# A change to a kernel

A Trainium2 kernel in raw Bass. Each change is traced through the code before it is run; then its result is given, and at the end why.

## The inputs

From the reference program:

~~~python
D_MODEL = 1024
BATCH = 1
SEQ = 2048
DEPTH = 1
D_MIX = D_MODEL
HG_HEADS = 4
HG_DK = 64
HG_DV = 64
HG_WIDTH = HG_HEADS * HG_DV
HG_CHUNK = 64
POOL_WINDOWS = (2, 4, 8, 16)
POOL_GROUPS = len(POOL_WINDOWS)
POOL_GDIM = 64
POOL_WIDTH = POOL_GROUPS * POOL_GDIM
ATT_HEADS = 8
ATT_KV_HEADS = 2
ATT_HDIM = 64
ATT_WIDTH = ATT_HEADS * ATT_HDIM
WINDOW = 128
ATT_BLOCK = WINDOW
D_FF = 2816
CONV_WIDTH = 3
EPS = 1e-6
IN_COLS = (HG_HEADS * HG_DK, HG_HEADS * HG_DK, HG_WIDTH, HG_WIDTH, POOL_WIDTH,
           ATT_WIDTH, ATT_KV_HEADS * ATT_HDIM, ATT_KV_HEADS * ATT_HDIM)
IN_SPLITS = tuple(int(s) for s in np.cumsum(IN_COLS)[:-1])
D_IN = sum(IN_COLS)
kernel_name = 'hymba_style_hybrid_block'
_drawn_inputs = setup_inputs
def setup_inputs(seed: int = 0) -> dict:
    key = jax.random.key(seed)
    ks = jax.random.split(key, 20)
    def nrm(k, shape, scale):
        return jax.random.normal(k, shape, jnp.float32) * scale
    return {
        'x': nrm(ks[0], (BATCH, SEQ, D_MODEL), 1.0),
        'c': nrm(ks[1], (BATCH, D_MODEL), 1.0),
        'w_ada': nrm(ks[2], (DEPTH, D_MODEL, 6 * D_MODEL), D_MODEL ** -0.5),
        'b_ada': nrm(ks[3], (DEPTH, 6 * D_MODEL), 0.01),
        'g_pre_mix': 1.0 + nrm(ks[4], (DEPTH, D_MODEL), 0.1),
        'g_post_mix': 1.0 + nrm(ks[5], (DEPTH, D_MODEL), 0.1),
        'w_in': nrm(ks[6], (DEPTH, D_MODEL, D_IN), D_MODEL ** -0.5),
        'hg_lb_logits': nrm(ks[7], (DEPTH, HG_HEADS * HG_DK), 1.0),
        'hg_norm': 1.0 + nrm(ks[8], (DEPTH, HG_DV), 0.1),
        'pool_w': nrm(ks[9], (DEPTH, POOL_GROUPS, POOL_GDIM, POOL_GDIM), POOL_GDIM ** -0.5),
        'pool_scale': 1.0 + nrm(ks[10], (DEPTH, POOL_WIDTH), 0.1),
        'attn_sinks': nrm(ks[11], (DEPTH, ATT_HEADS), 1.0),
        'w_out': nrm(ks[12], (DEPTH, D_MIX, D_MODEL), D_MIX ** -0.5),
        'g_pre_ffn': 1.0 + nrm(ks[13], (DEPTH, D_MODEL), 0.1),
        'g_post_ffn': 1.0 + nrm(ks[14], (DEPTH, D_MODEL), 0.1),
        'w_up': nrm(ks[15], (DEPTH, D_MODEL, 2 * D_FF), D_MODEL ** -0.5),
        'conv_w': nrm(ks[16], (DEPTH, CONV_WIDTH, 2 * D_FF), CONV_WIDTH ** -0.5),
        'conv_b': nrm(ks[17], (DEPTH, 2 * D_FF), 0.01),
        'w_down': nrm(ks[18], (DEPTH, D_FF, D_MODEL), D_FF ** -0.5),
    }
def setup_inputs(seed=0):
    import zlib
    import numpy as np
    out = dict(_drawn_inputs(seed))
    spreads = {}
    factors = {'b_ada': 3.644, 'attn_sinks': 8.0, 'conv_b': 8.0}
    for name, (base, spread) in spreads.items():
        noise = np.random.default_rng([zlib.crc32(name.encode()), seed]).standard_normal(out[name].shape)
        drawn = base * np.exp(spread * noise) if base else spread * noise
        out[name] = jnp.asarray(drawn.astype(out[name].dtype))
    for name, factor in factors.items():
        out[name] = (out[name] * factor).astype(out[name].dtype)
    return out
~~~

## The kernel

This version passes the check below. Parts that the changes do not touch are left out, as marked.

~~~python
import concourse.bass as bass
from concourse import mybir
from contextlib import ExitStack
P = 128
D = 1024
S = 2048
BT = 512
NB = S // BT
TT = BT // P
KD = D // P
DIN = 2048
FF = 2816
# ... lines 13 to 22 left out
UK = 8
RING = 4
IN_PAIRS = (2, 0, 4, 14, 6, 10, 12, 8)
U_IN, U_OUT = 16, 8
OFF_OUT = U_IN
OUT_K = ((4, 5), (6, 7), (0, 1), (2, 3))
NS = (2, 2, 2, 2, 3)
NF = len(NS)
LG = NF - 1
ST0 = tuple(sum(NS[:f]) for f in range(NF))
STEPS = sum(NS)
PRODUCTS = ("A11 B11", "A12 B21", "S1 T1", "S2 T2", "S4 B22", "S3 T3", "A22 T4")
# ... lines 35 to 81 stand in the diff
ADA_SETS = 6 * D // 512
# ... lines 83 to 88 left out
FILL = {0: (13, 4, 8), 1: (14, 0, 2), 2: (14, 2, 5), 3: (14, 5, 8), 4: (15, 0, 2), 5: (15, 2, 4), 6: (15, 4, 6), 7: (15, 6, 8)}
# ... lines 90 to 96 stand in the diff
    def __call__(self, ins):
        self.n += 1
        ins.then_inc(self.sem, 1)
        self.eng.wait_ge(self.sem, self.base + self.n)
def hymba_block(nc, x, c, w_ada, b_ada, g_pre_mix, g_post_mix, w_in, hg_norm, pool_w, pool_scale,
# ... lines 102 to 111 left out
    w_in_d = w_in.rearrange("l (k p) n -> p (l k) n", p=P)
# ... lines 113 to 119 stand in the diff
            return at.enter_context(nc.sbuf_tensor(name, shape, dt))
        def sem(name):
            return ctx.enter_context(nc.semaphore(name))
# ... lines 123 to 128 left out
        raw = sb("raw", [P, 2, UK, 256])
        slot_at = lambda v: wt[:, v, :, :, :] if v < RING else wt_more[:, v - RING, :, :, :]
        wh, wl = (lambda v: slot_at(v)[:, 0, :, :]), (lambda v: slot_at(v)[:, 1, :, :])
# ... lines 132 to 135 left out
        T32 = sb("T32", [P, 2, BT])
# ... lines 137 to 174 left out
        XN = sb("XN", [P, TT, D], fp32, nrm)
# ... lines 176 to 193 left out
        A = mb("A", [P, TT, HH, CH])
# ... lines 195 to 224 left out
        Y = fb("Y", [P, TT, D])
# ... lines 226 to 252 left out
        ps = ctx.enter_context(nc.psum_tensor("ps", [P, 8, 512], fp32))
        names = """ada0 ada1 ada2 ada3 ada4 ada5 ada6 ada7 ada8 ada9 ada_taken ada_col ident_ready params2 mod_read ab_ready next_loaded next_sq next_r raw0 raw1 w_hi w_lo unit_done ada_mm params const_ready stage_tr stage_taken cact_ready dg_ready
          g_mm g_taken x_loaded out_stored prep_r xn_ready prep_tr t32_ready t32_hi xn_high y_read t32_split acc_taken softplus logk k_ready qk_ready
          b_ready q_softplus q_sub q_exp q_ready bexp qe_ready kdd kdexp kd_ready lev_sub lev_exp z_ready level_mm level_taken
# ... lines 257 to 276 stand in the diff
            def rows(dst, p0, src, n):
                sp.dma_start(stage[p0:p0 + n, dst, :], src.rearrange("l (r q) -> (l r) q", q=P)).then_inc(s["params"], 16)
            def load(slot, src, kt):
                sp.dma_start(raw[:, slot, 0:kt, :], src).then_inc(s[f"raw{slot}"], 16)
            def load_ada(e, h):
                slot, _ = ada_use(e, h)
# ... lines 283 to 310 left out
                             pool_w[0, a:4 - a:3 - 2 * a, :, :].rearrange("g c d -> c g d")).then_inc(s["params2"], 16)
# ... lines 312 to 336 stand in the diff
                sp.dma_start(XR[:], x_d[ds(b * BT, BT), :].rearrange("(t p) d -> p t d", p=P))\
# ... lines 338 to 350 left out
            def first_block():
# ... lines 352 to 399 left out
                sp.wait_ge(s["prep_tr"], 16)
                for r in range(4):
# ... lines 402 to 415 stand in the diff
                        if 0 < f < LG and i == 0 and u == 3:
                            for r in range(4):
# ... lines 418 to 449 stand in the diff
# ... lines 450 to 454 left out
        def _(pool):
# ... lines 456 to 500 left out
            def low(n):
# ... lines 502 to 534 stand in the diff
# ... lines 535 to 540 left out
            def ada_rows(e):
                for h in range(2):
                    slot, use = ada_use(e, h)
# ... lines 544 to 568 left out
            def gate_rows(i):
                pe.wait_ge(s["dg_ready"], i + 1)
# ... lines 571 to 583 stand in the diff
                    mm(ps[:, bank, :], w, hTl[:, k, :], start=False, stop=False)
                    ins = mm(ps[:, bank, :], wl(slot)[:, k, :], hTh[:, k, :], start=False, stop=(k == KD - 1))
# ... lines 586 to 727 left out
                def tokens_g():
                    pe.wait_ge(s["acc_taken"], eb_ + 10)
                    token_major((5, 6), [two_tiles(UT, 0, g) for g in range(2)])
                for u in range(2 if first else 0, 6):
# ... lines 732 to 741 stand in the diff
# ... lines 742 to 903 left out
                for k in range(4, KD):
# ... lines 905 to 922 stand in the diff
                            pe.wait_ge(s["t32_ready"], tb + (4 + k + 1))
                            pe.wait_ge(s["acc_taken"], eb_ + (E_IN + k - 3))
# ... lines 925 to 929 left out
                def up_tile(n, k):
                    slot = slot_of(b, n)
                    mm(ps[:, 0, :], wh(slot)[:, k, :], hTh[:, k, :], start=(k == 0), stop=False)
                    mm(ps[:, 0, :], wl(slot)[:, k, :], hTh[:, k, :], start=False, stop=False)
                    pe.wait_ge(s["t32_split"], tb + (4 + k + 1))
# ... lines 935 to 942 stand in the diff
                            pe.wait_ge(s["t32_ready"], tb + 12)
                        elif q == 2:
                            pe.wait_ge(s["acc_taken"], eb_ + (E_IN + 4 * (ST0[f] + 1) + 2 + t + 1))
                        else:
                            name, count = evac(b, *((f - 1, 6), (f - 1, 1), None, (f, 0), (f, 2), (f, 3), (f, 5))[q], t)
                            pe.wait_ge(s[name], count)
                        tok = slice(t * P, t * P + P)
                        bank = BANK[q] + t
                        for k in range(2):
                            pe.wait_ge(s["p_ready"], b * (2 * STEPS) + (2 * (ST0[f] + k) + (1 if LEFT[q] < 3 else 2)))
                            h, l = pTh[:, k, LEFT[q], tok], pTl[:, k, LEFT[q], tok]
                            w_hi_, w_lo_ = (flat3(w(slot_of(b, n)))[:, k * 512:k * 512 + 512] for w in (wh, wl))
                            mm(ps[:, bank, :], h, w_hi_, start=(k == 0 and q < 3), stop=False, skip_group_check=True)
                            mm(ps[:, bank, :], l, w_hi_, start=False, stop=False, skip_group_check=True)
                            ins = mm(ps[:, bank, :], h, w_lo_, start=False, stop=(k == 1), skip_group_check=True)
                        if t == 0:
                            ins.then_inc(s["dn_tile"], 1)
                    ins.then_inc(s["unit_done"], 1)
                def hidden(k, t):
                    return tuple(y[:].rearrange("p i j n -> p (i j n)")[:, k * BT + t * P:k * BT + t * P + P] for y in (pTh, pTl))
# ... lines 963 to 973 stand in the diff
                                transposed(k, 4 + k % 4, range(TT)).then_inc(s["prep_tr"], 1)
                        free = None
                        weights(n)
                        if u < 4:
                            pe.wait_ge(s["p_ready"], b * (2 * STEPS) + (2 * ST0[LG] + DN_K[i][-1] + 1))
                            if u == 0:
# ... lines 980 to 986 stand in the diff
                            last_down_units()
# ... lines 988 to 994 stand in the diff
                        for i, n in enumerate(units):
                            for j, k in enumerate(DN_K[2 + i]):
                                h, l = hidden(k, t)
                                w_hi_, w_lo_ = (flat3(w(slot_of(b, n)))[:, j * 512:j * 512 + 512] for w in (wh, wl))
# ... lines 999 to 1007 left out
# ... lines 1008 to 1015 stand in the diff
# ... lines 1016 to 1021 left out
        def _(act):
# ... lines 1023 to 1052 left out
            for k in range(KD):
# ... lines 1054 to 1062 left out
                if k >= 2:
                    act.wait_ge(s["t32_split"], k - 1)
                act.activation(T32[:, k % 2, :], ps[:, 4 + k % 4, :], ACT.Identity, scale=AB[:, 0, 0, k:k + 1],
# ... lines 1066 to 1088 stand in the diff
                        i = ADA_AFTER[u] - ADA_PRE
                        act.wait_ge(s["ada_col"], ADA_PRE + i + 1)
                        act.activation(MOD[:, 16 + 4 * i:20 + 4 * i], ps[:, ADA_BANK, 0:4], ACT.Copy).then_inc(s["mod_read"], 1)
# ... lines 1092 to 1316 left out
                for u in (2, 3):
                    refill(OFF_OUT + U_OUT + u)
                def up_step(f, i):
# ... lines 1320 to 1330 stand in the diff
                    take_up(0)
# ... lines 1332 to 1340 left out
# ... lines 1341 to 1367 stand in the diff
# ... lines 1368 to 1374 left out
                for f in range(NF):
                    for i in range(NS[f]):
# ... lines 1377 to 1388 stand in the diff
                        step(act.activation(cv[:, t, :], Y[:, t, 0:512], ACT.Square, accum_out=oh[:, 0, t:t + 1]))
# ... lines 1390 to 1405 left out
        def _(dve):
            V = nc.vector
            tt, ts, stt = V.tensor_tensor, V.tensor_scalar, V.scalar_tensor_tensor
            pre_ = Steps(dve, s["dve_up"])
# ... lines 1410 to 1477 left out
# ... lines 1478 to 1483 stand in the diff
                    dve.wait_ge(s["prep_r"], b * TT + t + 1)
                    if t == TT - 1:
                        ts(XN[:, t, 0:P], ident[:], rs[:, 2, t:t + 1], None, ALU.mult).then_inc(s["xn_ready"], 1)
# ... lines 1487 to 1489 left out
                def split(q, k):
                    dve.wait_ge(s["t32_ready"], tb + (q + 1))
                    V.tensor_copy(hTh[:, k, :], T32[:, q % 2, :]).then_inc(s["t32_hi"], 1)
                    dve.wait_ge(s["t32_hi"], b * 20 + (q + 1))
                    tt(hTl[:, k, :], T32[:, q % 2, :], hTh[:, k, :].bitcast(fp32), ALU.subtract)\
                        .then_inc(s["t32_split"], 1)
# ... lines 1496 to 1687 left out
                n_pre = pre_.n
                def tile_done(ph, n, t):
# ... lines 1690 to 1696 stand in the diff
# ... lines 1697 to 1712 left out
# ... lines 1713 to 1745 stand in the diff
                            if last:
                                dve.wait_ge(s["y_added"], sums_ + (4 * n + t + 1))
                                step(tt(XN[:, t, n * 512:n * 512 + 512], y, G[:, 1, n * 512:n * 512 + 512], ALU.mult))
                                if n and t:
                                    finished(t - 1, slice(0, D))
                def up_step(f, i):
                    st_ = ST0[f] + i
# ... lines 1753 to 1770 left out
                    def token_half_sums():
# ... lines 1772 to 1775 left out
                        up(tt(s2, s1, a11, ALU.subtract))
                        tt(s4, a12, s2, ALU.subtract).then_inc(s["sums_ready"], 1)
# ... lines 1778 to 1790 stand in the diff
# ... lines 1791 to 1794 left out
                    if f == LG and i == 2 and not last:
                        dve.wait_ge(s["next_r"], b + 2)
                        for t in range(TT):
                            ts(XN[:, t, :], XN[:, t, :], rs[:, 0, t:t + 1], None, ALU.mult).then_inc(s["xn_ready"], 1)
                    conv(2)
# ... lines 1800 to 1813 stand in the diff
# ... lines 1814 to 1841 left out
~~~

## The check

Each version is built for the chip and then run in the instruction-level simulator with its race detector on. The run must end, and the outputs must be finite and agree with the reference within bounds. A version can fail by a data race, a semaphore race, a deadlock, NaN or inf, wrong values, a read of memory that it has not written, or a refusal by the build. The simulator fills memory that was never written with NaN and refuses most reads of bytes that still belong to an earlier tile.

## Change 1, to the kernel above

~~~diff
--- before.py
+++ after.py
@@ -35,47 +35,78 @@
 LEFT = (0, 2, 3, 4, 6, 5, 1)
 BANK = (4, 6, 2, 4, 2, 4, 4)
 DEST = ((2, 0), (2, 0), (0, 1), (2, 1), (2, 1), (0, 1), (0, 0))
-RAW_OF = (0, 1, 4, 0, 3, 2, 1)
-T_TURN = {2: 1, 5: 2, 3: 3, 6: 4}
+FINAL = {(2, 0): 1, (2, 1): 4, (0, 1): 5, (0, 0): 6}
+SUM_AT = {2: 0, 3: 3, 5: 2, 6: 1}
+SUM_TURN = {2: 1, 5: 2, 3: 3, 6: 4}
+SUMS = tuple(sorted(SUM_AT))
+QUARTER_OF = (0, 1, None, 4)
 COPIES, ADDS = (0, 2, 3, 6), (1, 4, 5)
-Y_SUMS = 2 * len(ADDS) + (LG - 1) * 14
-Y_ADDS = Y_SUMS + 8
-FINAL = {(2, 0): 1, (2, 1): 4, (0, 1): 5, (0, 0): 6}
 DN_K = ((0, 1), (2,), (3, 4), (5,))
-def sequence():
-    up, down, n = {}, {}, U_IN + U_OUT
-    for f in range(NF):
-        for i in range(NS[f]):
-            for u in range(4):
-                up[f, i, u], n = n, n + 1
-                if f and i == 0 and u == 1:
-                    down[f - 1] = n
-                    n += 7
-    down[LG] = n
-    return up, down, n + 8
-UP_UNIT, DN_UNIT, UNITS = sequence()
-assert UNITS % RING == 0
-UP_OF = {n: key for key, n in UP_UNIT.items()}
-DN_OF = {DN_UNIT[f] + q: (f, q) for f in range(LG) for q in range(7)}
+class Plan:
+    def __init__(self, per_group):
+        self.up, self.down, n = {}, {}, U_IN + U_OUT
+        for f in range(NF):
+            for i in range(NS[f]):
+                for u in range(4):
+                    self.up[f, i, u], n = n, n + 1
+                    if f and i == 0 and u == 1:
+                        self.down[f - 1] = n
+                        n += per_group
+        self.down[LG] = n
+        self.units = n + 8
+        self.up_of = {n: key for key, n in self.up.items()}
+        self.dn_of = {self.down[f] + q: (f, q) for f in range(LG) for q in range(per_group)}
+    def width(self, n):
+        return 512 * len(DN_K[(n - self.down[LG]) % 4]) if n >= self.down[LG] else 1024
+FIRST, REST = Plan(4), Plan(7)
+assert FIRST.units % RING == 0
+def row_of(n):
+    if n < U_IN + U_OUT:
+        return n
+    if n in FIRST.up_of:
+        return REST.up[FIRST.up_of[n]]
+    if n in FIRST.dn_of:
+        f, r = FIRST.dn_of[n]
+        return None if QUARTER_OF[r] is None else REST.down[f] + QUARTER_OF[r]
+    return REST.down[LG] + n - FIRST.down[LG]
+def kept(n):
+    return sum(row_of(m) is not None for m in range(n % RING, n + 1, RING))
 def pair_of(n):
-    if n in UP_OF:
-        f, i, u = UP_OF[n]
+    if n in FIRST.up_of:
+        f, i, u = FIRST.up_of[n]
         return (U_IN + U_OUT) // 2 + 2 * (ST0[f] + i) + u // 2, u % 2
-    if n >= DN_UNIT[LG]:
-        v = n - DN_UNIT[LG]
+    if n >= FIRST.down[LG]:
+        v = n - FIRST.down[LG]
         return (U_IN + U_OUT) // 2 + 2 * STEPS + v // 2, v % 2
     return n // 2, n % 2
-def width(n):
-    return 512 * len(DN_K[(n - DN_UNIT[LG]) % 4]) if n >= DN_UNIT[LG] else 1024
+def is_sum(n):
+    return n in REST.dn_of and REST.dn_of[n][1] in SUMS
 SLOTS = 6
 LATER = (4, 5, 0, 1, 2, 3)
 def slot_of(b, n):
-    return LATER[((b - 1) * UNITS + n) % SLOTS] if b else n % RING
+    return LATER[((b - 1) * REST.units + n) % SLOTS] if b else n % RING
+def fetched(b, n):
+    g = (b - 1) * REST.units + n
+    return sum(not is_sum(m) or m >= REST.units for m in range(g % SLOTS, g + 1, SLOTS))
+def stored(n):
+    return sum(is_sum(m) for m in range(n % SLOTS, n + 1, SLOTS))
+def before(b):
+    if not b:
+        return 0, 0, 0
+    return FIRST.units + (b - 1) * REST.units, Y_ADDS0 + (b - 1) * Y_ADDS, 6 * LG + (b - 1) * 7 * LG
+Y_SUMS0 = (LG - 1) * 8
+Y_ADDS0 = Y_SUMS0 + 8
+Y_SUMS = 2 * len(ADDS) + (LG - 1) * 14
+Y_ADDS = Y_SUMS + 8
 def evac(b, f, q, t):
+    y0 = before(b)[1]
+    if b == 0:
+        return ("y_copied", 4 * q + t + 1) if f == 0 else ("y_added", (f - 1) * 8 + 4 * q + t + 1)
     if f == 0:
-        name, of = ("y_copied", COPIES) if q in COPIES else ("y_added", ADDS)
-        return name, b * (8 if q in COPIES else Y_ADDS) + (2 * of.index(q) + t + 1)
-    return "y_added", b * Y_ADDS + (2 * len(ADDS) + (f - 1) * 14 + 2 * q + t + 1)
+        return ("y_copied", b * 8 + (2 * COPIES.index(q) + t + 1)) if q in COPIES else ("y_added", y0 + 2 * ADDS.index(q) + t + 1)
+    return "y_added", y0 + (2 * len(ADDS) + (f - 1) * 14 + 2 * q + t + 1)
+def final(b, t, n):
+    return evac(b, LG - 1, FINAL[t // 2 * 2, n], t % 2) if b else evac(b, LG - 1, n, t)
 E_IN = U_IN
 EVACS = E_IN + 4 * STEPS
 G_BANKS = (4, 7, 4, 7)
@@ -90,7 +121,8 @@
 def ada_use(e, h):
     slot = ADA_SLOT[e][h]
     return slot, sum(s == slot for p in ADA_SLOT[:e] for s in p) + 1
-ACT_STEPS, DVE_STEPS, UP_STEPS = 28, 76, 19 * sum(NS[:LG]) + 16 * NS[LG]
+ACT_STEPS, DVE_STEPS = 28, 76
+UP_STEPS0, UP_STEPS = 16 * STEPS, 19 * ST0[LG] + 16 * NS[LG]
 class Steps:
     def __init__(self, eng, sem, base=0):
         self.eng, self.sem, self.base, self.n = eng, sem, base, 0
@@ -113,7 +145,7 @@
     w_out_d = w_out.rearrange("l (k p) n -> p (l k) n", p=P)
     w_up_d = w_up.rearrange("l (k p) n -> p (l k) n", p=P)
     w_down_d = w_down.rearrange("l (k p) n -> p (l k) n", p=P)
-    split_w = nc.dram_tensor("split_w", [UNITS, P, 2, UK * P], fp32, kind="Internal").ap()
+    split_w = nc.dram_tensor("split_w", [REST.units, P, 2, UK * P], fp32, kind="Internal").ap()
     ctx = ExitStack()
     with ctx:
         def sb(name, shape, dt=fp32, at=ctx):
@@ -257,20 +289,22 @@
           tok_tr tok_taken dstate_mm state_ready pool_ready pool_mm intra_mm hgo_mm hgo_taken oss_ready or_ready g_softplus g_sub g_exp o_squared o_ready hgt_tr
           k_copied att_hi att_lo p_norm p_norm_a recip vd_ready p_masked s_mm row_max probs es_ready p_tr p_copied pv_mm tile_done half_ready premul fin_r fin_done conv_done gelu_done
           prod_ready sums_ready ph_ready p_ready y_added y_copied dn_tile t_added dq0 dq1 dq2 dq3 act_steps dve_steps dve_up act_ada pool_steps pe_fence dve_fence
-          kept0 kept1 kept2 kept3 pair0 pair1 pair2 pair3 pair4 pair5""".split()
+          kept0 kept1 kept2 kept3 sum0 sum1 sum2 sum3 sum4 sum5 pair0 pair1 pair2 pair3 pair4 pair5""".split()
         s = {n: sem(n) for n in names}
         hidden_at = lambda y, k: y[:].rearrange("p i j n -> p (i j n)")[:, k * BT:k * BT + BT]
         flat3 = lambda y: y.rearrange("p k n -> p (k n)")
-        def quarter(r):
-            return XN[:, r, :] if r < 4 else T32[:].rearrange("p a n -> p (a n)")
         def split_place(n):
-            hi, lo = (flat3(w(n % RING))[:, 0:width(n)] for w in (wh, wl))
-            if n in DN_OF:
-                return quarter(RAW_OF[DN_OF[n][1]]), hi, lo
+            width = FIRST.width(n)
+            hi, lo = (flat3(w(n % RING))[:, 0:width] for w in (wh, wl))
+            if n in FIRST.dn_of:
+                return XN[:, FIRST.dn_of[n][1], :], hi, lo
             pair, half = pair_of(n)
-            if n in UP_OF or n < OFF_OUT:
+            if n in FIRST.up_of or n < OFF_OUT:
                 return raw[:, pair % 2, :, half * P:half * P + P], wh(n % RING), wl(n % RING)
-            return flat3(raw[:, pair % 2, :, :])[:, half * 1024:half * 1024 + width(n)], hi, lo
+            return flat3(raw[:, pair % 2, :, :])[:, half * 1024:half * 1024 + width], hi, lo
+        def sum_place(n):
+            f, q = REST.dn_of[n]
+            return XN[:, SUM_AT[q], :], flat3(wh(slot_of(1, n))), flat3(wl(slot_of(1, n)))
         block = ctx.enter_context(nc.Block())
         @block.sync
         def _(sp):
@@ -312,25 +346,35 @@
             sp.wait_ge(s["ada_mm"], 1)
             load_set(4)
             sp.sem_inc(s["out_stored"], 64)
+            def both(slot):
+                return slot_at(slot).rearrange("p a k n -> p a (k n)").bitcast(fp32)
             def keep(n):
-                src = slot_at(n % RING).rearrange("p a k n -> p a (k n)").bitcast(fp32)
-                if width(n) == UK * P:
-                    sp.dma_start(split_w[n], src).then_inc(s[f"kept{n % RING}"], 16)
+                row, width = row_of(n), FIRST.width(n)
+                if row is None:
+                    return
+                if width == UK * P:
+                    sp.dma_start(split_w[row], both(n % RING)).then_inc(s[f"kept{n % RING}"], 16)
                 else:
-                    sp.dma_start(split_w[n][:, :, 0:width(n)], src[:, :, 0:width(n)]).then_inc(s[f"kept{n % RING}"], 16)
+                    sp.dma_start(split_w[row][:, :, 0:width], both(n % RING)[:, :, 0:width]).then_inc(s[f"kept{n % RING}"], 16)
+            def keep_sum(n):
+                slot, (f, q) = slot_of(1, n), REST.dn_of[n]
+                sp.wait_ge(s["w_lo"], FIRST.units + 4 * f + SUMS.index(q) + 1)
+                sp.dma_start(split_w[n], both(slot)).then_inc(s[f"sum{slot}"], 16)
             def fetch(b, n):
-                slot = slot_of(b, n)
+                slot, width = slot_of(b, n), REST.width(n)
                 if b == 1:
-                    sp.wait_ge(s[f"kept{n % RING}"], 16 * (n // RING + 1))
-                dst = slot_at(slot).rearrange("p a k n -> p a (k n)").bitcast(fp32)
-                if width(n) == UK * P:
-                    sp.dma_start(dst, split_w[n]).then_inc(s[f"pair{slot}"], 16)
+                    first_n = next(m for m in range(FIRST.units) if row_of(m) == n)
+                    sp.wait_ge(s[f"kept{first_n % RING}"], 16 * kept(first_n))
+                    if n >= SLOTS and is_sum(n - SLOTS):
+                        sp.wait_ge(s[f"sum{slot}"], 16 * stored(n - SLOTS))
+                if width == UK * P:
+                    sp.dma_start(both(slot), split_w[n]).then_inc(s[f"pair{slot}"], 16)
                 else:
-                    sp.dma_start(dst[:, :, 0:width(n)], split_w[n][:, :, 0:width(n)]).then_inc(s[f"pair{slot}"], 16)
+                    sp.dma_start(both(slot)[:, :, 0:width], split_w[n][:, :, 0:width]).then_inc(s[f"pair{slot}"], 16)
             def load_quarter(f, r):
                 par, half = r % 2, r // 2
                 j0 = 2 * ST0[f]
-                sp.dma_start(quarter(r).rearrange("p (k n) -> p k n", n=512),
+                sp.dma_start(XN[:, r, :].rearrange("p (k n) -> p k n", n=512),
                              w_down_d[:, j0 + par:j0 + 4:2, half * 512:half * 512 + 512]).then_inc(s[f"dq{r}"], 16)
             def load_x(b):
                 sp.wait_ge(s["pv_mm"], b * 8 + 8)
@@ -402,14 +446,14 @@
                     load_quarter(0, r)
                 def load_last(p):
                     rows_ = 2 * ST0[LG] + 3 * (p % 2)
-                    pair, _ = pair_of(DN_UNIT[LG] + 2 * p)
+                    pair, _ = pair_of(FIRST.down[LG] + 2 * p)
                     sp.dma_start(by512(flat3(raw[:, pair % 2, :, :])[:, 0:1536]),
                                  w_down_d[:, rows_:rows_ + 3, (p // 2) * 512:(p // 2) * 512 + 512]).then_inc(s[f"raw{pair % 2}"], 16)
-                for n in range(OFF_OUT + U_OUT, UNITS):
+                for n in range(OFF_OUT + U_OUT, FIRST.units):
                     sp.wait_ge(s["w_lo"], n + 1)
                     keep(n)
-                    if n in UP_OF:
-                        f, i, u = UP_OF[n]
+                    if n in FIRST.up_of:
+                        f, i, u = FIRST.up_of[n]
                         k = 2 * (ST0[f] + i) + u // 2 + 2
                         if u % 2:
                             load_up(k) if k < 2 * STEPS else load_last(k - 2 * STEPS)
@@ -418,32 +462,47 @@
                                 load_quarter(f, r)
                         if f == LG and i == 0 and u == 2:
                             load_next(0)
-                    elif n >= DN_UNIT[LG]:
-                        p = (n - DN_UNIT[LG]) // 2
-                        if n % 2 != DN_UNIT[LG] % 2 and p + 2 < 4:
+                    elif n >= FIRST.down[LG]:
+                        p = (n - FIRST.down[LG]) // 2
+                        if (n - FIRST.down[LG]) % 2 and p + 2 < 4:
                             load_last(p + 2)
                 for n in range(SLOTS):
                     if n < 2:
-                        sp.wait_ge(s["w_lo"], UNITS)
+                        sp.wait_ge(s["w_lo"], FIRST.units)
                     else:
-                        sp.wait_ge(s["unit_done"], UNITS + n - SLOTS + 1)
-                        sp.wait_ge(s[f"kept{n - 2}"], 4 * UNITS)
+                        sp.wait_ge(s["unit_done"], FIRST.units + n - SLOTS + 1)
+                        sp.wait_ge(s[f"kept{n - 2}"], 16 * kept(FIRST.units - SLOTS + n))
                     fetch(1, n)
                 store_out(0)
             def later_block(b, last):
-                ub_ = b * UNITS
+                ub_ = before(b)[0]
                 def refill(n):
+                    if b == 1 and is_sum(n):
+                        return
                     sp.wait_ge(s["unit_done"], ub_ + (n - SLOTS + 1))
                     fetch(b, n)
                 for u in range(SLOTS, OFF_OUT + SLOTS):
                     refill(u)
                 load_x(b)
-                for n in range(OFF_OUT + SLOTS, UNITS):
+                for n in range(OFF_OUT + SLOTS, REST.units):
                     refill(n)
-                    if n == UP_UNIT[LG, 0, 2] and not last:
+                    if b == 1 and is_sum(n - 2):
+                        keep_sum(n - 2)
+                    if n in REST.up_of and b == 1:
+                        f, i, u = REST.up_of[n]
+                        if f < LG and i == 0 and u == 2:
+                            if f:
+                                sp.wait_ge(s["w_lo"], FIRST.units + 4 * f)
+                            else:
+                                sp.wait_ge(s["prep_tr"], b * 16 + 16)
+                            for r in (0, 2, 3, 1):
+                                load_quarter(f, r)
+                    if n == REST.up[LG, 0, 2] and not last:
+                        if b == 1:
+                            sp.wait_ge(s["w_lo"], FIRST.units + 4 * LG)
                         load_next(b)
                 for u in range(0 if last else SLOTS):
-                    sp.wait_ge(s["unit_done"], ub_ + (UNITS + u - SLOTS + 1))
+                    sp.wait_ge(s["unit_done"], ub_ + (REST.units + u - SLOTS + 1))
                     fetch(b + 1, u)
                 store_out(b, last)
             first_block()
@@ -502,33 +561,25 @@
                 src, hi, lo = split_place(n)
                 pool.wait_ge(s["w_hi"], n + 1)
                 pool.tensor_tensor(lo, src, hi.bitcast(fp32), ALU.subtract).then_inc(s["w_lo"], 1)
-            def differ(out_, a, c):
-                pool.tensor_tensor(quarter(out_), quarter(a), quarter(c), ALU.subtract).then_inc(s["t_added"], 1)
             pool.wait_ge(s["w_lo"], RING)
-            for n in range(RING, UNITS):
+            for n in range(RING, FIRST.units):
                 pool.wait_ge(s["unit_done"], n - RING + 1)
                 low(n)
-                if n in UP_OF and UP_OF[n][0] < LG and UP_OF[n][1:] == (1, 1):
-                    f = UP_OF[n][0]
-                    if f == 0:
-                        pool.wait_ge(s["t32_split"], 8 + 12)
-                    else:
-                        pool.wait_ge(s["w_lo"], DN_UNIT[f - 1] + 7)
-                    for r in (0, 2):
-                        pool.wait_ge(s[f"dq{r}"], 16 * (f + 1))
-                    differ(4, 2, 0)
-                    pool.wait_ge(s["dq3"], 16 * (f + 1))
-                    pool.wait_ge(s["t_added"], 4 * f + 1)
-                    differ(2, 3, 2)
-                if n in DN_OF and DN_OF[n][1] == 0:
-                    f = DN_OF[n][0]
-                    pool.wait_ge(s["w_lo"], n + 1)
-                    differ(0, 3, 4)
-                if n in DN_OF and DN_OF[n][1] == 3:
-                    f = DN_OF[n][0]
-                    pool.wait_ge(s["w_lo"], DN_UNIT[f] + 2)
-                    pool.wait_ge(s["t_added"], 4 * f + 3)
-                    differ(1, 1, 0)
+            def differ(f, turn, out_, a, c):
+                for r in (a, c):
+                    pool.wait_ge(s[f"dq{r}"], 16 * (LG + f + 1))
+                if turn > 1:
+                    pool.wait_ge(s["t_added"], 4 * f + turn - 1)
+                pool.tensor_tensor(XN[:, out_, :], XN[:, a, :], XN[:, c, :], ALU.subtract).then_inc(s["t_added"], 1)
+            for f in range(LG):
+                differ(f, 1, 0, 2, 0)
+                differ(f, 2, 2, 3, 2)
+                differ(f, 3, 3, 3, 0)
+                differ(f, 4, 1, 1, 3)
+                for j, q in enumerate(SUMS):
+                    src, hi, lo = sum_place(REST.down[f] + q)
+                    pool.wait_ge(s["w_hi"], FIRST.units + 4 * f + j + 1)
+                    pool.tensor_tensor(lo, src, hi.bitcast(fp32), ALU.subtract).then_inc(s["w_lo"], 1)
         @block.tensor
         def _(pe):
             mm, tr = nc.tensor.matmul, nc.tensor.transpose
@@ -571,13 +622,18 @@
                 mm(ps[:, G_BANKS[i], :], ones[:], DG(i),
                    start=True, stop=True).then_inc(s["g_mm"], 1)
             def one_block(b, first, last=False):
-                ub_, eb_, tb = b * UNITS, b * EVACS, b * 20 + 8
+                plan = FIRST if first else REST
+                ub_, eb_, tb = before(b)[0], b * EVACS, b * 20 + 8
                 def weights(n):
                     if first:
                         pe.wait_ge(s["w_hi"], n + 1)
                         pe.wait_ge(s["w_lo"], n + 1)
+                    elif b == 1 and is_sum(n):
+                        f, q = REST.dn_of[n]
+                        pe.wait_ge(s["w_hi"], FIRST.units + 4 * f + SUMS.index(q) + 1)
+                        pe.wait_ge(s["w_lo"], FIRST.units + 4 * f + SUMS.index(q) + 1)
                     else:
-                        pe.wait_ge(s[f"pair{slot_of(b, n)}"], 16 * (((b - 1) * UNITS + n) // SLOTS + 1))
+                        pe.wait_ge(s[f"pair{slot_of(b, n)}"], 16 * fetched(b, n))
                 def k_tile(slot, k, bank):
                     w = wh(slot)[:, k, :]
                     mm(ps[:, bank, :], w, hTh[:, k, :], start=(k == 0), stop=False)
@@ -732,10 +788,10 @@
                     if not first and u < 2:
                         pe.wait_ge(s["t32_ready"], tb - 1 + u)
                     if not first and u < 4:
-                        pe.wait_ge(s["y_added"], b * Y_ADDS - 8 + u + 1)
+                        pe.wait_ge(s["y_added"], before(b)[1] - 8 + u + 1)
                     unit(u)
                 if not first:
-                    pe.wait_ge(s["y_added"], b * Y_ADDS)
+                    pe.wait_ge(s["y_added"], before(b)[1])
                 unit(6, {3: tokens_v})
                 level(0, 2)
                 level(1, 2)
@@ -905,18 +961,18 @@
                     transposed(k, k, (TT - 1,)).then_inc(s["prep_tr"], 1)
                 def up_units(f, i, us):
                     for u in us:
-                        n, at = UP_UNIT[f, i, u], 4 * (ST0[f] + i) + u
+                        n, at = plan.up[f, i, u], 4 * (ST0[f] + i) + u
                         weights(n)
                         if f == 0:
                             pe.wait_ge(s["t32_ready"], tb + (4 + u + 1))
                         pe.wait_ge(s["acc_taken"], eb_ + (E_IN + at - 3))
-                        if f and i == 0 and u >= 2:
+                        if f and i == 0 and u >= 2 and not first:
                             name, count = evac(b, f - 1, 4, u - 2)
                             pe.wait_ge(s[name], count)
                         for k in range(KD):
                             k_tile(slot_of(b, n), k, u)
                 def first_two_up_units():
-                    n = UP_UNIT[0, 0, 0]
+                    n = plan.up[0, 0, 0]
                     for k in range(KD + 1):
                         if k < 2:
                             weights(n + k)
@@ -935,8 +991,33 @@
                     ins = mm(ps[:, 0, :], wh(slot)[:, k, :], hTl[:, k, :], start=False, stop=(k == KD - 1))
                     if k == KD - 1:
                         ins.then_inc(s["unit_done"], 1)
+                def plain_half(f, half):
+                    units = [FIRST.down[f] + 2 * half + par for par in range(2)]
+                    for i in range(2):
+                        for par, n in enumerate(units):
+                            if i == 0:
+                                weights(n)
+                            pe.wait_ge(s["p_ready"], 2 * (ST0[f] + i) + par + 1)
+                            w_hi_, w_lo_ = (flat3(w(n % RING))[:, i * 512:i * 512 + 512] for w in (wh, wl))
+                            for t in range(TT):
+                                if i == 0 and par == 0:
+                                    if half:
+                                        name, count = evac(0, f, 0, t)
+                                    elif f:
+                                        name, count = evac(0, f - 1, 1, t)
+                                    else:
+                                        name, count = "t32_ready", tb + 12
+                                    pe.wait_ge(s[name], count)
+                                h, l = hidden(2 * i + par, t)
+                                mm(ps[:, 4 + t, :], h, w_hi_, start=(i == 0 and par == 0), stop=False)
+                                mm(ps[:, 4 + t, :], l, w_hi_, start=False, stop=False)
+                                ins = mm(ps[:, 4 + t, :], h, w_lo_, start=False, stop=(i == 1 and par == 1))
+                                if i == 1 and par == 1 and t < TT - 1:
+                                    ins.then_inc(s["dn_tile"], 1)
+                            if i == 1:
+                                ins.then_inc(s["unit_done"], 1)
                 def down_unit(f, q):
-                    n = DN_UNIT[f] + q
+                    n = REST.down[f] + q
                     weights(n)
                     for t in range(2):
                         if q < 2 and f == 0:
@@ -963,11 +1044,11 @@
                 def last_down():
                     late = 1 if first else 0
                     for u in range(8):
-                        i, n = u % 4, DN_UNIT[LG] + u
+                        i, n = u % 4, plan.down[LG] + u
                         if not last and u in (0, 1 + late, 2 + late):
                             if u == 0:
                                 pe.wait_ge(s["xn_ready"], b * 8 + 12)
-                                pe.wait_ge(s["y_added"], b * Y_ADDS + Y_SUMS)
+                                pe.wait_ge(s["y_added"], before(b)[1] + (Y_SUMS0 if first else Y_SUMS))
                             for k in range(4) if u == 0 else (2 * (u - late) + 2, 2 * (u - late) + 3):
                                 if k >= 4:
                                     pe.wait_ge(s["t32_ready"], tb + (12 + k - 3))
@@ -980,7 +1061,7 @@
                                 free = ("acc_taken", eb_ + EVACS - 3)
                         elif u == 4:
                             if last:
-                                pe.wait_ge(s["y_added"], b * Y_ADDS + Y_SUMS)
+                                pe.wait_ge(s["y_added"], before(b)[1] + (Y_SUMS0 if first else Y_SUMS))
                             else:
                                 pe.wait_ge(s["t32_ready"], tb + 20)
                         elif u == 6 and last:
@@ -988,7 +1069,7 @@
                             break
                         product_tm(n, u // 4, DN_K[i], 1, hidden, i == 0, i == 3, free)
                 def last_down_units():
-                    units = [DN_UNIT[LG] + u for u in (6, 7)]
+                    units = [plan.down[LG] + u for u in (6, 7)]
                     for n in units:
                         weights(n)
                     for t in range(TT):
@@ -1008,8 +1089,8 @@
                 up_units(0, 1, range(4))
                 for f in range(1, NF):
                     up_units(f, 0, (0, 1))
-                    for q in range(7):
-                        down_unit(f - 1, q)
+                    for q in range(2 if first else 7):
+                        plain_half(f - 1, q) if first else down_unit(f - 1, q)
                     up_units(f, 0, (2, 3))
                     for i in range(1, NS[f]):
                         up_units(f, i, range(4))
@@ -1066,23 +1147,31 @@
                                bias=AB[:, 0, 1, k:k + 1]).then_inc(s["t32_ready"], 1)
             high(3)
             def one_block(b, first, last=False):
-                ub_, eb_, tb = b * UNITS, b * EVACS, b * 20 + 8
+                plan = FIRST if first else REST
+                ub_, eb_, tb = before(b)[0], b * EVACS, b * 20 + 8
                 step = Steps(act, s["act_steps"], b * ACT_STEPS)
                 def refill(n):
-                    if n >= UNITS or not first:
+                    if n >= FIRST.units or not first:
                         return
                     act.wait_ge(s["unit_done"], n - RING + 1)
-                    act.wait_ge(s[f"kept{n % RING}"], 16 * (n // RING))
-                    if n in DN_OF:
-                        f, q = DN_OF[n]
-                        if q in T_TURN:
-                            act.wait_ge(s["t_added"], 4 * f + T_TURN[q])
-                        else:
-                            act.wait_ge(s[f"dq{RAW_OF[q]}"], 16 * (f + 1))
+                    act.wait_ge(s[f"kept{n % RING}"], 16 * kept(n - RING))
+                    if n in FIRST.dn_of:
+                        f, r = FIRST.dn_of[n]
+                        act.wait_ge(s[f"dq{r}"], 16 * (f + 1))
                     else:
                         pair, _ = pair_of(n)
                         act.wait_ge(s[f"raw{pair % 2}"], 16 * (pair // 2 + 1))
                     high(n)
+                def sum_high(n):
+                    if b != 1 or not is_sum(n):
+                        return
+                    f, q = REST.dn_of[n]
+                    src, hi, _ = sum_place(n)
+                    act.wait_ge(s["unit_done"], ub_ + (n - SLOTS + 1))
+                    if is_sum(n - SLOTS):
+                        act.wait_ge(s[f"sum{slot_of(1, n)}"], 16 * stored(n - SLOTS))
+                    act.wait_ge(s["t_added"], 4 * f + SUM_TURN[q])
+                    act.activation(hi, src, ACT.Copy).then_inc(s["w_hi"], 1)
                 def modulation(u):
                     if first and u in ADA_AFTER:
                         ada_take(ADA_AFTER[u])
@@ -1320,11 +1409,12 @@
                     st_ = ST0[f] + i
                     m, jb = b * (4 * STEPS) + 4 * st_, b * (2 * STEPS) + 2 * st_
                     def take_up(u):
-                        n = UP_UNIT[f, i, u]
+                        n = plan.up[f, i, u]
                         act.wait_ge(s["unit_done"], ub_ + (n + 1))
                         act.wait_ge(s["conv_done"], m + (u + 1))
                         act.activation(ub[:, u, 2:], ps[:, u, :], ACT.Copy).then_inc(s["acc_taken"], 1)
                         refill(n + RING)
+                        sum_high(n + SLOTS)
                     def gelu(u):
                         act.wait_ge(s["conv_done"], m + (4 + u + 1))
                         act.activation(cv[:, u, :], cv[:, u, :], ACT.Gelu_apprx_tanh).then_inc(s["gelu_done"], 1)
@@ -1341,27 +1431,29 @@
                     if f == LG and i == NS[LG] - 1:
                         act.preload_act_table_set("natural_log_exp_and_others")
                     flat = lambda y: y.rearrange("p a n -> p (a n)")
-                    if f == LG:
+                    if f == LG or first:
                         for u in range(2):
                             act.wait_ge(s["prod_ready"], jb + (u + 1))
                             act.activation(hidden_at(pTh, 2 * i + u), flat(P32[:, 2 * u:2 * u + 2, :]), ACT.Copy).then_inc(s["ph_ready"], 1)
                         return
                     act.wait_ge(s["prod_ready"], jb + 2)
                     act.activation(flat(pTh[:, i, 0:3, :]), flat(P32[:, 1:4, :]), ACT.Copy).then_inc(s["ph_ready"], 1)
-                    act.wait_ge(s["sums_ready"], b * ST0[LG] + (st_ + 1))
+                    act.wait_ge(s["sums_ready"], (b - 1) * ST0[LG] + (st_ + 1))
                     act.activation(flat(pTh[:, i, 3:7, :]), flat(P32[:, 4:8, :]), ACT.Copy).then_inc(s["ph_ready"], 1)
                 def down(f):
-                    for q in range(7):
-                        n = DN_UNIT[f] + q
-                        for t in range(2 if f == 0 and q in COPIES else 0):
-                            if t:
+                    for q in range(4 if first else 7):
+                        n = plan.down[f] + q
+                        copied = (range(TT) if q % 2 else ()) if first else range(2 if q in COPIES else 0)
+                        for t in copied if f == 0 else ():
+                            if t == len(copied) - 1:
                                 act.wait_ge(s["unit_done"], ub_ + (n + 1))
                             else:
-                                act.wait_ge(s["dn_tile"], b * (7 * LG) + (7 * f + q + 1))
-                            t0, half = DEST[q]
-                            act.activation(Y[:, t0 + t, half * 512:half * 512 + 512], ps[:, BANK[q] + t, :],
+                                act.wait_ge(s["dn_tile"], before(b)[2] + (q // 2 * 3 + t + 1 if first else q + 1))
+                            t0, half = (0, q // 2) if first else DEST[q]
+                            act.activation(Y[:, t0 + t, half * 512:half * 512 + 512], ps[:, (4 if first else BANK[q]) + t, :],
                                            ACT.Copy).then_inc(s["y_copied"], 1)
                         refill(n + RING)
+                        sum_high(n + SLOTS)
                 def next_squares():
                     act.wait_ge(s["next_loaded"], b * 16 + 32)
                     act.wait_ge(s["t32_split"], tb + 12)
@@ -1377,12 +1469,12 @@
                         up_step(f, i)
                 for u in range(4):
                     if u:
-                        refill(DN_UNIT[LG] + u + RING)
+                        refill(plan.down[LG] + u + RING)
                     for k in (range(4), (4, 5), (6, 7), ())[u] if not last else ():
                         prep(0, k)
                         if k == 1:
-                            refill(DN_UNIT[LG] + RING)
-                sums_ = b * Y_ADDS + Y_SUMS
+                            refill(plan.down[LG] + RING)
+                sums_ = before(b)[1] + (Y_SUMS0 if first else Y_SUMS)
                 if last:
                     for t in range(TT):
                         act.wait_ge(s["y_added"], sums_ + t + 1)
@@ -1478,6 +1570,7 @@
             for a in range(2):
                 pre_(ts(corr[:, a, :], corr[:, a, :], wcol[:, a:a + 1], 1.0, ALU.mult, ALU.max))
             def one_block(b, first, last=False):
+                plan = FIRST if first else REST
                 eb_, tb = b * EVACS, b * 20 + 8
                 step = Steps(dve, s["dve_steps"], b * DVE_STEPS)
                 def normalise(t):
@@ -1690,7 +1783,7 @@
                     if t < TT - 1:
                         dve.wait_ge(s["tile_done"], b * 12 + (6 * ph + 3 * n + t + 1))
                     else:
-                        dve.wait_ge(s["unit_done"], b * UNITS + ((DN_UNIT[LG] if ph else OFF_OUT) + 4 * n + 4))
+                        dve.wait_ge(s["unit_done"], before(b)[0] + ((plan.down[LG] if ph else OFF_OUT) + 4 * n + 4))
                 for t in range(TT):
                     dve.wait_ge(s["half_ready"], b * (2 * TT + 1) + t + 1)
                     tt(XN[:, t, 0:512], ps[:, t, :], G[:, 0, 0:512], ALU.mult).then_inc(s["premul"], 1)
@@ -1713,33 +1806,45 @@
                 normalise(TT - 1)
                 for k in range(KD):
                     split(4 + k, k)
-                up = Steps(dve, s["dve_up"], b * UP_STEPS + n_pre)
+                up = Steps(dve, s["dve_up"], (UP_STEPS0 + (b - 1) * UP_STEPS if b else 0) + n_pre)
                 def finished(t, part):
                     dve.wait_ge(s["fin_r"], b * 2 * TT + TT + t + 1)
                     stt(XT[:, t, part], XN[:, t, part], rs[:, 3, t:t + 1], XT[:, t, part], ALU.mult, ALU.add)\
                         .then_inc(s["fin_done"], 1)
                 def down(f):
+                    if first:
+                        for half in range(2 if f else 0):
+                            for t in range(TT):
+                                if t == TT - 1:
+                                    dve.wait_ge(s["unit_done"], FIRST.down[f] + 2 * half + 2)
+                                else:
+                                    dve.wait_ge(s["dn_tile"], 6 * f + 3 * half + t + 1)
+                                name, count = evac(0, f - 1, half, t)
+                                dve.wait_ge(s[name], count)
+                                y = Y[:, t, half * 512:half * 512 + 512]
+                                tt(y, y, ps[:, 4 + t, :], ALU.add).then_inc(s["y_added"], 1)
+                        return
                     for q in range(7):
                         for t in range(0 if f == 0 and q in COPIES else 2):
                             if t:
-                                dve.wait_ge(s["unit_done"], b * UNITS + (DN_UNIT[f] + q + 1))
+                                dve.wait_ge(s["unit_done"], before(b)[0] + (REST.down[f] + q + 1))
                             else:
-                                dve.wait_ge(s["dn_tile"], b * (7 * LG) + (7 * f + q + 1))
-                            before = max((g, p) for g in range(LG) for p in range(7) if DEST[p] == DEST[q] and (g, p) < (f, q))
-                            name, count = evac(b, *before, t)
+                                dve.wait_ge(s["dn_tile"], before(b)[2] + (7 * f + q + 1))
+                            last_sum = max((g, p) for g in range(LG) for p in range(7) if DEST[p] == DEST[q] and (g, p) < (f, q))
+                            name, count = evac(b, *last_sum, t)
                             dve.wait_ge(s[name], count)
                             t0, half = DEST[q]
                             y = Y[:, t0 + t, half * 512:half * 512 + 512]
                             tt(y, y, ps[:, BANK[q] + t, :], ALU.add).then_inc(s["y_added"], 1)
                 def last_down():
-                    sums_ = b * Y_ADDS + Y_SUMS
+                    sums_ = before(b)[1] + (Y_SUMS0 if first else Y_SUMS)
                     if not last:
                         for k in range(KD):
                             split(12 + k, k)
                     for n in range(2):
                         for t in range(TT):
                             tile_done(1, n, t)
-                            name, count = evac(b, LG - 1, FINAL[t // 2 * 2, n], t % 2)
+                            name, count = final(b, t, n)
                             dve.wait_ge(s[name], count)
                             y = Y[:, t, n * 512:n * 512 + 512]
                             tt(y, y, ps[:, 4 * n + t, :], ALU.add).then_inc(s["y_added"], 1)
@@ -1778,13 +1883,13 @@
                     def hidden_low(part):
                         dve.wait_ge(s["ph_ready"], jb + (part + 1))
                         flat_ = lambda y: y.rearrange("p a n -> p (a n)")
-                        if f == LG:
+                        if f == LG or first:
                             k = 2 * i + part
                             tt(hidden_at(pTl, k), flat_(P32[:, 2 * part:2 * part + 2, :]), hidden_at(pTh, k).bitcast(fp32),
                                ALU.subtract).then_inc(s["p_ready"], 1)
                             return
                         if part:
-                            dve.wait_ge(s["sums_ready"], b * ST0[LG] + (st_ + 1))
+                            dve.wait_ge(s["sums_ready"], (b - 1) * ST0[LG] + (st_ + 1))
                         of = slice(3, 7) if part else slice(0, 3)
                         tt(flat_(pTl[:, i, of, :]), flat_(P32[:, of.start + 1:of.stop + 1, :]),
                            flat_(pTh[:, i, of, :].bitcast(fp32)), ALU.subtract).then_inc(s["p_ready"], 1)
@@ -1800,14 +1905,14 @@
                     gated(0)
                     conv(3)
                     gated(1)
-                    if f < LG:
+                    if f < LG and not first:
                         token_half_sums()
                     hidden_low(0)
                     hidden_low(1)
                 for f in range(NF):
                     for i in range(NS[f]):
                         up_step(f, i)
-                assert up.n == UP_STEPS, up.n
+                assert up.n == (UP_STEPS if b else UP_STEPS0), up.n
                 last_down()
                 if last:
                     for h in range(2):
~~~

### Trace

1. The diff, in order.
 - Constants: `sequence()` becomes `Plan`, with `FIRST=Plan(4)` and `REST=Plan(7)`. New are `row_of`, `kept`, `is_sum`, `fetched`, `stored`, `before`, `final` and a new `evac`.
 - `UP_STEPS0` is added. `split_w` has `REST.units` rows. Semaphores `sum0..5` are added.
 - `split_place` reads XN quarters. `quarter` over T32 goes. `sum_place` is new.
 - SP: `keep` by row, `keep_sum`, a new `fetch`, quarter loads in block 1, a gate on `load_next`.
 - Pool: `differ` moves after the first-block lows.
 - PE: `weights` gets a sum case, `plain_half` uses banks 4..7, and y_added bases change.
 - ACT: `refill` counts, `sum_high`, plain hidden copies, `down`.
 - DVE: `down`, `final`, step bases, plain `hidden_low`.

2. Plans. STEPS is 11. FIRST: 24 + 44 + 16 + 8 = 92, and 92 % 4 = 0. Its downs start at 34, 46, 58, 70 and 84. REST: 24 + 44 + 28 + 8 = 104, with downs at 34, 49, 64, 79 and 96. `QUARTER_OF=(0,1,None,4)` sends B11, B21 and B22 to products 0, 1 and 4. `load_quarter` has `par, half = r % 2, r // 2`, so r=3 is B22 and r=2 is B12. The rows match. Last-group widths depend on (n-84)%4 and (n-96)%4, the same order.

3. Does block 0's plain product match its operands? `plain_half` unit par holds k-tiles j0+par and j0+par+2 in columns i*512, and uses `hidden(2 * i + par, t)`. ACT writes `hidden_at(pTh, 2 * i + u)` from `P32[:, 2u:2u+2]`, the layout the last group already uses. The Strassen copies agree with it: A11 is P32[1] with destination tiles 2..3, A12 is P32[3]. Values agree.

4. PSUM in `plain_half`. Half 0 of group 0 waits `t32_ready` tb+12, that is, all eight prep tiles taken. Half 1 waits `evac(0,f,0,t)`; a later group waits `evac(0,f-1,1,t)`. dn_tile rises 3 per half, 24 in the block, as `before` has with 6*LG. The fourth tile is read after unit_done 36 (unit 35) for group 0 half 0, and DVE's `FIRST.down[f]+2*half+2` is the same count. y_copied reaches 8 and y_added 24, then 32. `last_down` waits 24 before banks 4..7. The bank 2/3 wait dropped with `not first` guarded product 4, which block 0 no longer has.

5. Can PE and ACT wait on each other there? Unit 34's done comes only after unit 35 has its weights. Unit 35 was refilled after unit 31, unit 36 after unit 32, unit 37 after unit 33. ACT's q=0 refill waits unit_done 35, q=1 copies four tiles, and half 1 needs just those copies. No cycle.

6. Are pTh rows overwritten while read? Step (f+1,0) hidden copies follow conv(2), printed before `gated(0)`, which needs unit 2, issued on PE after `plain_half`. The Trainium skill says matmuls complete in program order. That closes it.

7. Ring reuse in block 0. Refill waits `16 * kept(n - RING)`. Refill 40 replaces unit 36, whose row is None: no store was issued and kept(36) equals kept(32). Only unit_done matters. At the end fetch(1,2) writes slot 0 after unit_done 89 (unit 88) and kept(88). Slots 1..3 follow with 89..91.

8. Quarters in block 0. Group f's load is at u == 3; for f=1 that is n=39, w_lo ≥ 40, past lows 34..37. `load_next(0)` is at n=74 with w_lo ≥ 75, past lows 70..73. XN is free. With nothing in T32, the prep buffer has one user fewer.

9. Block 1 quarters. Prep transposes total 8, 16 (block 0), 24 (next prep), 32 (block 1 FFN). `wait_ge(prep_tr, 32)` precedes the f=0 load at n=26. The transposes are issued before any up unit, so SP holding back fetch 27 cannot stop them. For f=1 the load is at n=41 behind w_lo ≥ 96, all four lows of group 0. ACT's reads are ordered before through w_hi. dq counts are 16*(4+f+1), single DMA in flight per semaphore.

10. The sums. Turn 1: XN0=B12-B11. Turn 2: XN2=B22-B12. Turn 3: XN3=B22-XN0. Turn 4: XN1=B21-XN3. The earlier code formed the same four with the same signs, and `SUM_AT` (2:0, 3:3, 5:2, 6:1) names them. Each turn waits the former's t_added, so overwriting row 3 follows its read in turn 2. All are SBUF operands, legal for GpSimd.

11. `sum_high`. Sums 36, 37, 39, 40 are triggered at 30, 31, 33, 34, all visited by `take_up` or `down`. They wait unit_done 92+n-5, i.e. the tenant n-6. w_hi is 93..96; Pool waits the same in `SUMS` order. No sum has a sum six units before it.

12. Stores of the sums. `keep_sum(36)` comes at n=38, 37 at 39, 39 at 41, 40 at 42. Fetches 42, 43, 45, 46 reuse their slots and wait `sum{slot}` at 16*stored. Each such fetch is later in SP's order than its store. Block 2's reads of sum rows come after those waits, so the DRAM bytes have landed. For f=3, sum 85 is stored at 87 and 91 waits it. `pair` waits use `fetched`, which skips just the rows block 1 does not fetch, and counts all from g=104 on.

13. Is there a cycle at n=41? SP waits w_lo 96, which needs sum 40, which needs unit 34 done. Units through 41 are fetched. ACT's sum_high(51) comes at unit 45, after the f=1 loads. At n=86 the wait of 108 needs only unit 79 for sum 85. No cycle; load_next then finds XN free.

14. Remaining counters. UP_STEPS0 is 176 without the three extra steps; DVE asserts it. sums_ready starts with block 1, hence (b-1)*8. Later dn_tile base is 24 + 28(b-1); y_added base is 32 + (b-1)*Y_ADDS. `final(0,t,n)` is 16+4n+t+1, the group-3 addition to that tile. Six more semaphores give about 137 of the 256 on the core, of which some are reserved. Left-out lines could name removed constants; nothing printed shows it.

15. Weighing. No fault was found. The riskiest new access is block 1's quarter load over XN, closed by prep_tr 32 and `w_lo` at 92+4f. Next is the sum slots' reuse, closed by `sum{slot}`. The forecast is that the version passes.

Verdict before the run: it passes the check (chance of passing: 84 in 100).

### Result

The version passed the check. It also gave the right result on a Trainium2 chip.

## Why change 1 passed

A near version failed with a data race:

~~~text
RaceCondition: Single-core race (core 0)
WRITE(XN) without proper synchronization with prior op READ(XN) which is Pool instruction #183, but this WRITE is only synchronized with Pool instructions through #182. The current op is SDMA packets on HWDGE queue of SP (qSPDynamicHW) engines 0,1,2,3,4,5,6,7,8,9,10,11,12,13,14,15 (#291 on engine 0).
Prior Instruction I-1604 :  PL TensorTensor wait:S[w_hi]>=108 out=[dt.float32r@wt_more_set+3072:[[4096, 128], [1, 1024]]] in=[dt.float32@XN_set+1024:[[4096, 128], [1, 1024]], dt.float32@wt_more_set+2048:[[4096, 128], [1, 1024]]] op=AluOpType.subtract  update:S[w_lo]++1
[cut]
~~~

From that version to this one:

~~~diff
--- before.py
+++ after.py
@@ -499,4 +499,6 @@
                                 load_quarter(f, r)
                     if n == REST.up[LG, 0, 2] and not last:
+                        if b == 1:
+                            sp.wait_ge(s["w_lo"], FIRST.units + 4 * LG)
                         load_next(b)
                 for u in range(0 if last else SLOTS):
~~~

The easiest place to break is SP's `load_next(b)` in block 1. It is called at `n == REST.up[LG, 0, 2]`, unit 86. XN may still hold the group-3 weight sums then: those of units 81, 82, 84 and 85, formed by Pool's `differ` and read by ACT and Pool through `sum_place`. The printed guard is `sp.wait_ge(s["w_lo"], FIRST.units + 4 * LG)`, 92 + 16 = 108.

The near version lacks exactly those two lines. At n=86 it still ran `keep_sum(84)`, whose wait is w_lo ≥ 92 + 12 + 2 + 1 = 107. `keep_sum(85)`, with 108, comes only at n=87. SP was therefore ordered one Pool subtract short, as the message says: #183 read, synchronised through #182. The message's reader waits `S[w_hi]>=108` and reads `XN_set+1024`, which is `XN[:, 1, :]`. `SUM_AT` gives row 1 to product 6, unit 85. The writer is an SP DMA into XN. Between SP's waits for 107 and 108 the near version issues only the store of unit 84, `load_next` and the fetch of unit 87. The store and the fetch do not write XN, so the writer is `load_next`, whose body is left out.

Block 1's quarter loads for groups 1 to 3 have the same kind of guard, `FIRST.units + 4 * f`; group 0's waits for `prep_tr`. The deciding rule comes from the message and the code: an SP DMA overwriting a buffer needs a wait that covers its last reader on a compute engine, here Pool. The 108 is the last `w_lo` increment.

The trace in hindsight. The forecast was right. Step 13 decided it: it places the wait of 108 before `load_next`, shows that sum 85 needs only unit 79, so no cycle arises, and finds XN free. Step 9 closes the like risk for the quarter loads. Step 15 ranked the quarter load as riskiest, while the near version's race lies at `load_next`. Step 14 left open whether unprinted lines still name removed constants; the pass settles that for the build. The claim that the transposes precede any up unit in step 9 rests partly on left-out lines. The pass also settles the cycles asked about in steps 5 and 13.

To carry over. When a change keeps a load buffer in use into a later block, find the buffer's last reader there and check that the wait before each overwriting DMA covers that reader. A wait for the previous reader, here 107 against 108, leaves a race.
